# A change to a kernel

A Trainium2 kernel in Tile for eight cores. Each change is traced through the code before it is run; then its result is given, and at the end why.

## The inputs

From the reference program:

~~~python
D_MODEL = 1024
BATCH = 1
SEQ = 1024
DEPTH = 2
N_MIXERS = 2
N_ATTN_LAYERS = (DEPTH + 1) // 2
N_POOL_LAYERS = DEPTH // 2
GRID_W = 64
EPS = 1e-6
HEAD_DIM = 64
N_HEADS = D_MODEL // HEAD_DIM
N_KV_HEADS = 4
GQA_GROUP = N_HEADS // N_KV_HEADS
Q_BLOCK = 128
ROPE_THETA = 10000.0
ROPE_PAIRS = HEAD_DIM // 4
QKV_DIM = (N_HEADS + 2 * N_KV_HEADS) * HEAD_DIM
POOL_WINDOWS = (2, 4, 8, 16)
N_POOL_GROUPS = len(POOL_WINDOWS)
POOL_GROUP_W = D_MODEL // N_POOL_GROUPS
MEM_LEN = 256
X_HEADS = 4
X_HEAD_DIM = D_MODEL // X_HEADS
D_FF = 2816
CONV_W = 3
kernel_name = "hybrid_axial_gqa_pool_encoder"
_drawn_inputs = setup_float32
def setup_float32(seed: int = 0) -> dict:
    key = jax.random.key(0)
    ks = jax.random.split(key, 24)
    f32 = jnp.float32
    def nrm(k, shape, scale):
        return jax.random.normal(k, shape, f32) * scale
    def gain(k, shape):
        return 1.0 + 0.05 * jax.random.normal(k, shape, f32)
    na, nb = N_ATTN_LAYERS, N_POOL_LAYERS
    return {
        "x": nrm(ks[0], (BATCH, SEQ, D_MODEL), 1.0),
        "mem": nrm(ks[1], (BATCH, MEM_LEN, D_MODEL), 1.0),
        "attn_norm": gain(ks[2], (na, D_MODEL)),
        "attn_w_qkv": nrm(ks[3], (na, D_MODEL, QKV_DIM), D_MODEL ** -0.5),
        "attn_q_gain": gain(ks[4], (na, HEAD_DIM)),
        "attn_k_gain": gain(ks[5], (na, HEAD_DIM)),
        "attn_w_o": nrm(ks[6], (na, N_HEADS * HEAD_DIM, D_MODEL), (N_HEADS * HEAD_DIM) ** -0.5),
        "pool_norm": gain(ks[7], (nb, D_MODEL)),
        "pool_w": nrm(ks[8], (nb, N_POOL_GROUPS, POOL_GROUP_W, POOL_GROUP_W), POOL_GROUP_W ** -0.5),
        "pool_scale": gain(ks[9], (nb, D_MODEL)),
        "xattn_norm": gain(ks[10], (DEPTH, D_MODEL)),
        "mem_norm": gain(ks[11], (DEPTH, D_MODEL)),
        "xattn_w_q": nrm(ks[12], (DEPTH, D_MODEL, D_MODEL), D_MODEL ** -0.5),
        "xattn_w_kv": nrm(ks[13], (DEPTH, D_MODEL, 2 * D_MODEL), D_MODEL ** -0.5),
        "xattn_w_o": nrm(ks[14], (DEPTH, D_MODEL, D_MODEL), D_MODEL ** -0.5),
        "ffn_norm": gain(ks[15], (DEPTH, D_MODEL)),
        "ffn_w_up": nrm(ks[16], (DEPTH, D_MODEL, 2 * D_FF), D_MODEL ** -0.5),
        "ffn_conv_w": nrm(ks[17], (DEPTH, CONV_W, 2 * D_FF), CONV_W ** -0.5),
        "ffn_conv_b": nrm(ks[18], (DEPTH, 2 * D_FF), 0.02),
        "ffn_w_down": nrm(ks[19], (DEPTH, D_FF, D_MODEL), D_FF ** -0.5),
        "final_norm": gain(ks[20], (D_MODEL,)),
    }
def setup_float32(seed=0):
    import zlib
    import numpy as np
    out = dict(_drawn_inputs(seed))
    spreads = {}
    factors = {'attn_norm': 8.0,
     'attn_q_gain': 8.0,
     'attn_k_gain': 8.0,
     'xattn_norm': 7.677,
     'mem_norm': 5.33,
     'ffn_conv_b': 9.59,
     'pool_norm': 3.791,
     'pool_scale': 3.934,
     'ffn_norm': 3.691}
    for name, (base, spread) in spreads.items():
        noise = np.random.default_rng([zlib.crc32(name.encode()), seed]).standard_normal(out[name].shape)
        drawn = base * np.exp(spread * noise) if base else spread * noise
        out[name] = __import__('jax').numpy.asarray(drawn.astype(out[name].dtype))
    for name, factor in factors.items():
        out[name] = (out[name] * factor).astype(out[name].dtype)
    return out
def setup_inputs():
    return {k: jnp.asarray(v).astype(jnp.bfloat16) for k, v in setup_float32(0).items()}
~~~

## The kernel

This version passes the check below. Parts that the changes do not touch are left out, as marked.

~~~python
import ml_dtypes
import numpy as np
import concourse.tile as tile
import concourse.bass as bass
from concourse import mybir
from concourse.libnrt import PhysicalAddress, get_dma_mask_from_physical, logical_to_physical_core_id
AF = mybir.ActivationFunctionType
OP = mybir.AluOpType
AX = mybir.AxisListType
BF = mybir.dt.bfloat16
F16 = mybir.dt.float16
F32 = mybir.dt.float32
F32R = mybir.dt.float32r
PSUM = bass.MemoryType.PSUM
GRP = [list(range(8))]
S = 1024
# ... lines 17 to 31 left out
def _half_tables():
    full = np.zeros((4, S, S))
    t = np.arange(S)
    for g, w in enumerate(WINS):
        lo = np.clip(t - w // 2, 0, S)
# ... lines 37 to 56 left out
def kernel(tc, ins, outs):
    nc = tc.nc
    V, A, G, PE = nc.vector, nc.scalar, nc.gpsimd, nc.tensor
# ... lines 60 to 64 left out
    pid = nc.partition_id()
    from contextlib import ExitStack
    with ExitStack() as ctx:
        pool = lambda name, bufs=1, **kw: ctx.enter_context(tc.tile_pool(name=name, bufs=bufs, **kw))
        cp = pool("const")
        wk = pool("work")
        psum = {}
        psum_cm = tc.tile_pool(name="ps", bufs=1, space=PSUM)
        psum["p"] = psum_cm.__enter__()
        def ps(shape, dt=F32, name="p1"):
            return psum["p"].tile(shape, dt, name=name, tag="p1", bufs=4)
# ... lines 76 to 79 left out
        fp = pool("ffnw")
        mp = pool("mem")
        early = tc.tile_pool(name="early", bufs=1)
        ep = early.__enter__()
        h_idx = pid // 2
        m_idx = pid % 2
        table = [A.preload_act_table_set("natural_log_exp_and_others")]
        last_fn, last_copy = [None], [None]
        def after(inst, earlier):
            tc.add_manual_dep(inst.ins, earlier.ins.name,
# ... lines 90 to 109 left out
        for i, c0 in enumerate((1024, 0, 512)):
            w_ = ep.tile([128, 8, 512], BF, name=f"wqkv{i}", tag=f"wq{i}")
# ... lines 112 to 114 left out
            if i == 0:
                rope = cp.tile([128, 64], F32, name="rope")
                nc.sync.dma_start(out=rope[:], in_=rope_d[bass.ds(pid, 1), :, :].rearrange("o p f -> (o p) f"))
                idh = cp.tile([128, 128], F16, name="idh")
                nc.sync.dma_start(out=idh[:], in_=id_d[:, :])
                qkg = cp.tile([128, 128], BF, name="qkg")
                nc.sync.dma_start(out=qkg[:, 0:64], in_=ins["attn_q_gain"][0:1, :].to_broadcast([128, 64]))
                nc.sync.dma_start(out=qkg[:, 64:128], in_=ins["attn_k_gain"][0:1, :].to_broadcast([128, 64]))
        memb = mp.tile([128, 1024], BF, name="memb")
        nc.sync.dma_start(out=memb[:], in_=ins["mem"][0])
        grow = cp.tile([56, 128], BF, name="grow")
        for i, (nm, j) in enumerate([("pool_norm", 0), ("xattn_norm", 0), ("xattn_norm", 1),
                                     ("mem_norm", 0), ("mem_norm", 1), ("ffn_norm", 0), ("ffn_norm", 1)]):
# ... lines 128 to 139 stand in the diff
                              reason="transfer order")
        def dma(out, in_, gate):
            d = nc.sync.dma_start(out=out, in_=in_)
            if gate is not None:
                hold(d, gate)
        xw = {}
        def load_xw(l, gate, which=(1, 1, 1, 1)):
            kv = ins["xattn_w_kv"][l].rearrange("(k p) n -> p k n", p=128)
            srcs = (kv[:, :, bass.ds(h_idx * 256, 256)], kv[:, :, bass.ds(h_idx * 256 + 1024, 256)],
                    ins["xattn_w_q"][l].rearrange("(k p) n -> p k n", p=128),
                    ins["xattn_w_o"][l].rearrange("(k p) n -> p k n", p=128))
            for i in (0, 2, 1, 3):
                nm, src = ("xwk", "xwv", "xwq", "xwo")[i], srcs[i]
                if which[i]:
                    t = mp.tile([128, 2, 1024] if nm == "xwo" else [128, 8, 256], BF, name=nm)
                    xw[l, nm] = t
                    dma(t[:], src, gate)
# ... lines 157 to 161 left out
        def load_ffn(l, b, rp, gate=None):
            n = NB[b] * 128
            wg = rp.tile([128, 8, n], BF, name=f"wg{b}")
            dma(out=wg[:], in_=up_v[l][:, :, bass.ds(m_idx * 1408 + OFF[b] * 128, n)], gate=gate)
            wv = rp.tile([128, 8, n], BF, name=f"wv{b}")
            dma(out=wv[:], in_=up_v[l][:, :, bass.ds(m_idx * 1408 + (2816 + OFF[b] * 128), n)], gate=gate)
            ffw[l, b] = (wg, wv)
        wds = {}
        def load_wd(l, b, rp, gate=None):
# ... lines 171 to 181 stand in the diff
                for k in range(2):
                    tc.keep_in_program_order(G.tensor_tensor(
                        pws[:].rearrange("p (g k) n -> p g k n", k=2)[:, :, k, :],
                        pw[:].rearrange("p (g k) n -> p g k n", k=2)[:, :, k, :], pscl_v, op=OP.mult))
            return pws, products
        def warm(n, src=None):
            pt = ps([128, 512])
            src = half[:, 0:512] if src is None else src
            for _ in range(n):
                tc.keep_in_program_order(PE.matmul(pt[:], src[:, 0:128], src, start=True, stop=True))
# ... lines 192 to 198 left out
        pt = ps([128, 8], BF)
        PE.transpose(pt[:], grow0[:], idb[0:8, 0:8])
        V.tensor_copy(ga[:], pt[:])
        gains = {}
# ... lines 203 to 218 left out
        def rstd(src):
            sq = wk.tile([128, 1024], BF, name="sq")
            ss = wk.tile([128, 3], F32, name="ss2", bufs=2)
            for n in range(2):
                A.activation(sq[:, n * 512:(n + 1) * 512], src[:, n * 512:(n + 1) * 512], AF.Square, accum_out=ss[:, n:n + 1])
            V.tensor_scalar(ss[:, 2:3], ss[:, 0:1], 1.0 / 1024, 1e-6, op0=OP.mult, op1=OP.add)
            ln = wk.tile([128, 1], F32, name="ln", bufs=2)
            tabled(A.activation(ln[:], ss[:, 1:2], AF.Ln, bias=ss[:, 2:3], scale=1.0 / 1024))
            r = wk.tile([128, 1], F32, name="rs", bufs=2)
            tabled(A.activation(r[:], ln[:], AF.Exp, scale=-0.5))
            return r
        def add_x(px, first=None):
            x16 = wk.tile([128, 1024], F16, name="x16")
            for n in range(2):
# ... lines 233 to 239 stand in the diff
                    if first is not None:
                        last = tc.keep_in_program_order(G.tensor_tensor(x32[:, sl], x32[:, sl], first[:, sl], op=OP.add))
                    else:
                        last = V.tensor_tensor(x32[:, sl], px[n], x32[:, sl], op=OP.add)
                        after(last, last16)
                return last
            return x16, update
        def gained(dst, pt, gain, hf, nv):
            if nv:
                V.tensor_tensor(dst[:, hf * 4:hf * 4 + nv], pt[:, 0:nv],
                                gain[:, hf * 4:hf * 4 + nv].unsqueeze(2).to_broadcast([128, nv, 128]), op=OP.mult)
            for c in range(nv, 4):
                c8 = hf * 4 + c
                last_copy[0] = A.activation(dst[:, c8], pt[:, c, :], AF.Copy, scale=gain[:, c8:c8 + 1])
# ... lines 254 to 262 left out
        for hf in range(2):
# ... lines 264 to 272 left out
        idf = cp.tile([128, 128], F32R, name="idf")
        V.tensor_copy(idf[:], idh[:])
        rt = {}
        for i, nm in enumerate("qk"):
            gq = qkg[:, i * 64:(i + 1) * 64].rearrange("p (a t f) -> p a t f", a=2, t=2)
            c_ = rope[:, 0:32].rearrange("p (a f) -> p a f", a=2)
            s_ = rope[:, 32:64].rearrange("p (a f) -> p a f", a=2)
# ... lines 280 to 301 left out
        def rope_apply(src, H, nm, dst, eng=None):
# ... lines 303 to 312 left out
            if eng is not None:
                cpy = ep.tile([128, H, 64], F32, name="rcpy", tag="e2a")
                A.copy(cpy[:], src)
                src = cpy[:]
# ... lines 317 to 340 left out
            for i, d in enumerate(dst):
                sl = slice(i * 4, i * 4 + 4)
# ... lines 343 to 348 left out
        with tc.manual_schedule(engines={mybir.EngineType.PE}):
# ... lines 350 to 358 left out
            for g in range(4):
                PE.matmul(pt[:, g, :], k16[:, g, :], idf[:], start=True, stop=True)
            V.tensor_copy(ktm[:], pt[:])
            q_proj(0, 9, 16)
            q_proj(1)
        KT = ep.tile([128, 8, 512], F32R, name="KT")
        Vall = ep.tile([128, 8, 260], F16, name="Vall")
        G.memset(KT[64:128].bitcast(F32), 1.0)
        with tc.collective(replica_groups=GRP, shared_outs=[KT[0:64], Vall[:]], sems=1) as cc:
            (sem,) = cc.sems
# ... lines 369 to 384 stand in the diff
        AB = cp.tile([128, 2, 8, 1024], F16, name="AB")
        mem_out = {}
# ... lines 387 to 413 stand in the diff
                pt = ps([128, 4, 128])
                for c in range(4):
# ... lines 416 to 434 stand in the diff
            if w == "a":
                dst = AB[:, 0]
                inc = cc.remote_dma_broadcast_einops(dst.rearrange("p c (R m) -> p c R m", m=128), mem_out[l][w][:],
                                                     remote_sem=sem, repeat="R p c m -> S p c R m")
            else:
                dst = AB[:, 1]
                inc = cc.remote_dma_broadcast_einops(dst, mem_out[l][w][:], remote_sem=sem, repeat="R p f -> S p R f")
            return lambda: cc.wait_inc(sem, inc, acquire=[dst])
        KTv = KT[:].rearrange("p R (g f) -> p R g f", g=4)
# ... lines 444 to 446 left out
        def wo_tr(gg):
            oT = oTs[gg] = wk.tile([128, 2, 128], F16, name=f"oT{gg}")
            pt = ps([128, 2, 128], F16)
            for c in range(2):
                PE.transpose(pt[:, c, :], o16s[gg][:, c * 128:(c + 1) * 128], idh[:])
            V.tensor_copy(oT[:], pt[:])
        def wo_mm(gg):
            for n in range(2):
                for c in range(2):
                    PE.matmul(px[n], oTs[gg][:, c], wo[n][:, gg * 2 + c], start=(gg == 0 and c == 0), stop=(gg == 3 and c == 1))
        wo_v = ins["attn_w_o"][0].rearrange("(k p) n -> p k n", p=128)
        wo = []
        for n in range(2):
# ... lines 460 to 481 stand in the diff
            for R in range(a, b):
                pt = ps([128, 512])
                PE.matmul(pt[:], KTv[:, R, g, :], qa[g][:], start=True, stop=True)
                nexp[0] = A.activation(PTs[g][:, R, :], pt[:], AF.Exp)
        def pv(g):
            po = ps([128, 4, 65])
            for h in range(4):
                for R in range(8):
                    PE.matmul(po[:, h, :], PTs[g][:, R, h * 128:(h + 1) * 128], Vv[:, R, g, :], start=(R == 0), stop=(R == 7))
            rc = wk.tile([128, 4], F32, name="rc", bufs=2)
            V.reciprocal(rc[:], po[:, :, 64])
            o16 = ep.tile([128, 256], F16, name="o16", bufs=4)
            o16s.append(o16)
            V.tensor_tensor(o16[:].rearrange("p (h d) -> p h d", h=4), po[:, :, 0:64],
# ... lines 496 to 502 stand in the diff
                pt = ps([128, 88], BF)
                PE.transpose(pt[:], cwt[l][:], idb[0:88, 0:88])
                V.tensor_copy(cw[:, l, :], pt[:])
        def gather(w):
            with tc.collective(replica_groups=GRP, shared_outs=[AB[:, 0 if w == "a" else 1]], sems=1) as cc:
                send_ab(cc, cc.sems[0], 0, w)()
        with tc.manual_schedule(engines={mybir.EngineType.PE}):
            qT(0)
            load_gains()
            m()
# ... lines 513 to 565 stand in the diff
            load_ffn(0, 0, fp, nexp[0])
            load_wd(0, 0, fp)
            px = [ps2(f"px{n}")[:, 0:512] for n in range(2)]
            wo_tr(0)
            p2(3, 2, 4)
            wo_tr(1)
            wo_mm(0)
            p2(3, 4, 6)
            pv(2)
            wo_mm(1)
            p2(3, 6, 8)
            m1()
            wo_tr(2)
            m1()
            pv(3)
            wo_mm(2)
            load_cw()
# ... lines 583 to 590 stand in the diff
        psum_cm.__exit__(None, None, None)
        psum["p"] = pool("ps2", space=PSUM)
# ... lines 593 to 611 stand in the diff
                    pt = ps([128, 4, 128], F16)
# ... lines 613 to 620 stand in the diff
                        PE.matmul(pSs[n][:], hT[:, k], AB[:, 0, k, n * 512:(n + 1) * 512], start=(k == 0), stop=(k == 7))
                nm = wk.tile([128, 8], F32, name="nm")
                P = wk.tile([128, 4, 256], F16, name="P")
                sm = wk.tile([128, 4], F32, name="sm")
# ... lines 625 to 668 stand in the diff
            return d
        def ffn(l, x16, update, fill=()):
            hal = fw.tile([16, 1024], F16, name="hal")
            hp = fw.tile([128, 1024], F16, name="hp")
            rp = fw.tile([128, 1], F32, name="rp")
            rh = fw.tile([16, 1], F32, name="rh")
            rx = fw.tile([128, 1024], F16, name="rx")
            gain = gains[f"f{l}"]
            HT = fw.tile([128, 8, 261], F16, name="HT")
# ... lines 678 to 685 left out
            def up(j, a, b, start, stop):
                wg, wv = ffw[l, min(j // 3, 3)]
                r = j - 3 * min(j // 3, 3)
                for i, w_ in enumerate((wg, wv)):
                    if start:
                        pus[j, i] = ps([128, 261], name="pu")
                    for k in range(8):
                        PE.matmul(pus[j, i][:, a:b], w_[:, k, r * 128:(r + 1) * 128], HT[:, k, a:b],
                                  start=(start and k == 0), stop=(stop and k == 7))
                    if stop and not start:
# ... lines 696 to 713 stand in the diff
                cc.wait_inc(s2, 16, acquire=[rp[:]])
                cc.wait_inc(s3, i3, acquire=[rh[:]])
                dgo = scaled_id(r, "dgo")
                norm_T(x16, dgo, HT[:, :, 1:129])
# ... lines 718 to 731 stand in the diff
                pt = psa("ht")[:, 0:32].rearrange("p (c f) -> p c f", c=8)
                for c in range(8):
                    PE.matmul(pt[:, c, :], hal[:, c * 128:(c + 1) * 128], hs[:], start=True, stop=True)
# ... lines 735 to 753 stand in the diff
                def down(j, i, n):
                    y, wd, r = ys[j]
                    PE.matmul(acc[i][n][:], y[:, i, :], wd[:, r, n * 512:(n + 1) * 512],
                              start=(j == 0), stop=(j == 10 and i == 1))
                for j in range(11):
# ... lines 759 to 765 stand in the diff
                        pu = pus[j, i][:, 0:260].rearrange("p (i t) -> p i t", i=2)
                        t0 = fw.tile([128, 2, 128], F32, name=f"t0{i}", bufs=2)
                        A.activation(t0[:], pu[:, :, 1:129], AF.Identity, bias=cw[:, l, 66 + m:67 + m], scale=cw[:, l, 22 + m:23 + m])
                        t1 = fw.tile([128, 2, 128], F32, name=f"t1{i}", bufs=2)
                        V.scalar_tensor_tensor(t1[:], pu[:, :, 0:128], cw[:, l, m:m + 1], t0[:], op0=OP.mult, op1=OP.add)
                        t2 = fw.tile([128, 2, 128], F32, name=f"t2{i}", bufs=2)
                        V.scalar_tensor_tensor(t2[:], pu[:, :, 2:130], cw[:, l, 44 + m:45 + m], t1[:], op0=OP.mult, op1=OP.add)
                        ts.append(t2)
                    sg = fw.tile([128, 2, 128], F32, name="sg", bufs=2)
                    tabled(A.activation(sg[:], ts[0][:], AF.Silu))
                    y = fw.tile([128, 2, 128], BF, name="y", bufs=11)
                    V.tensor_tensor(y[:], sg[:], ts[1][:], op=OP.mult)
                    ys.append((y, wd, r))
                    if j >= 2:
                        down(j - 2, 1, 0)
                        down(j - 2, 1, 1)
                tx = [fw.tile([128, 512], F16, name=f"tx{n}") for n in range(2)]
                for n in range(2):
                    down(9, 1, n)
                    down(10, 1, n)
# ... lines 786 to 798 stand in the diff
                for n in range(2):
                    sl = slice(n * 512, (n + 1) * 512)
                    V.tensor_tensor(x32[:, sl], acc0[n], x32[:, sl], op=OP.add)
        def poolmix(x16, update):
            hal = wk.tile([128, 1024], F16, name="phal", tag="big")
            rh = fw.tile([128, 1], F32, name="prh")
            r = rstd(x16)
            with tc.collective(replica_groups=GRP, shared_outs=[hal[:], rh[:]], sems=2) as cc:
                s0, s1 = cc.sems
                ends = ((0, 64, 0, 8), (64, 128, 120, 128))
                i0 = sum([cc.remote_dma_broadcast_einops(hal[a:b], x16[c:d], remote_sem=s0, repeat="R p f -> S (R p) f")
                          for a, b, c, d in ends])
                i1 = sum([cc.remote_dma_broadcast_einops(rh[a:b], r[c:d], remote_sem=s1, repeat="R p f -> S (R p) f")
                          for a, b, c, d in ends])
                cc.wait_inc(s0, i0, acquire=[hal[:]])
                cc.wait_inc(s1, i1, acquire=[rh[:]])
            bands = []
            for i, rr in enumerate((r, rh)):
# ... lines 817 to 819 left out
                if i == 0:
                    update()
            with tc.manual_schedule(engines={mybir.EngineType.PE}):
                pts = [ps([128, 4, 128]) for _ in range(2)]
                warm(9)
                for src, o in ((x16, 0), (hal, 1)):
                    for c in range(8):
                        PE.matmul(pts[c // 4][:, c % 4, :], src[:, c * 128:(c + 1) * 128], bands[o][:, c // 2 * 128:c // 2 * 128 + 128],
                                  start=(o == 0 and c % 4 == 0), stop=(o > 0 and c % 4 == 3))
# ... lines 829 to 853 stand in the diff
                rank = arm.logical % 8
                phys = lambda r: logical_to_physical_core_id(arm.logical - rank + r, arm.node_id_4, trn_type="TRN2")
                if rank:
                    dst = phys(0)
                    pa = PhysicalAddress.from_phys(dst)
                    for n in range(2):
                        cc.remote_dma(fin[:, rank, n * 512:(n + 1) * 512], of[n][:], remote_sem=cc.sems[n], pid=pa.pnc,
                                      routing_id=pa.rid, dma_engine_mask=get_dma_mask_from_physical(arm.pa.phys, dst))
                else:
                    cc.wait_entry_barrier(synchronizes=[])
                    inc = sum(bin(get_dma_mask_from_physical(phys(r), phys(0))).count("1") for r in range(1, 8))
                    for n in range(2):
                        cc.wait_inc(cc.sems[n], inc, acquire=[fin[:, 1:8, n * 512:(n + 1) * 512]])
        ov = out[0].rearrange("(r p) f -> p r f", p=128)
        with tc.If(pid == 0):
            for n in range(2):
                sl = slice(n * 512, (n + 1) * 512)
                nc.scalar.dma_start(out=ov[:, 0, sl], in_=of[n][:])
            for n in range(2):
                sl = slice(n * 512, (n + 1) * 512)
                nc.sync.dma_start(out=ov[:, 1:8, sl], in_=fin[:, 1:8, sl])
~~~

## The check

Each version is built for the chip and then run in the instruction-level simulator with its race detector on. The run must end, and the outputs must be finite and agree with the reference within bounds. A version can fail by a data race, a semaphore race, a deadlock, NaN or inf, wrong values, a read of memory that it has not written, or a refusal by the build. The simulator fills memory that was never written with NaN and refuses most reads of bytes that still belong to an earlier tile. Tile gives a tile its slot at its first write; tiles of one tag take their slots in the order in which the code first writes them, while other ready work may be reordered; a deadlock over slots is found when the kernel is built.

## Change 1, to the kernel above

~~~diff
--- before.py
+++ after.py
@@ -128,12 +128,6 @@
             nc.sync.dma_start(out=grow[i * 8:(i + 1) * 8, :], in_=ins[nm][j].rearrange("(c p) -> c p", p=128))
         half = cp.tile([128, 1032], F16, name="half")
         nc.sync.dma_start(out=half[:], in_=half_d[bass.ds(pid, 1), :, :].rearrange("o p f -> (o p) f"))
-        cwt = [cp.tile([88, 128], BF, name=f"cwt{l}") for l in range(2)]
-        for l in range(2):
-            for t in range(4):
-                src = ins["ffn_conv_w"][l, t] if t < 3 else ins["ffn_conv_b"][l]
-                src = src.rearrange("(g c p) -> g c p", g=2, p=128)[:, bass.ds(m_idx * 11, 11), :]
-                nc.sync.dma_start(out=cwt[l][t * 22:t * 22 + 22, :], in_=src)
         def hold(dma, inst):
             tc.add_manual_dep(dma.ins, inst.ins.name,
                               mybir.DependencyInfo(mybir.DependencyClass.Sync, mybir.DependencyReason.DATA),
@@ -171,11 +165,11 @@
             wd = rp.tile([128, NB[b], 1024], BF, name=f"wd{b}")
             dma(out=wd[:], in_=dn_v[l][:, OFF[b]:OFF[b] + NB[b], :], gate=gate)
             wds[l, b] = wd
-        def late_consts():
+        def late_consts(gate):
             pscl = mp.tile([128, 1024], BF, name="pscl", tag="xwq")
-            nc.sync.dma_start(out=pscl[:], in_=ins["pool_scale"][0:1, :].to_broadcast([128, 1024]))
+            dma(out=pscl[:], in_=ins["pool_scale"][0:1, :].to_broadcast([128, 1024]), gate=gate)
             pw = mp.tile([128, 8, 256], BF, name="pw", tag="xwk")
-            nc.sync.dma_start(out=pw[:], in_=ins["pool_w"][0].rearrange("g (k p) n -> p (g k) n", p=128))
+            dma(out=pw[:], in_=ins["pool_w"][0].rearrange("g (k p) n -> p (g k) n", p=128), gate=gate)
             pws = cp.tile([128, 8, 256], F16, name="pws")
             pscl_v = pscl[:].rearrange("p (g n) -> p g n", g=4)
             def products():
@@ -233,7 +227,7 @@
                 sl = slice(n * 512, (n + 1) * 512)
                 last16 = V.tensor_tensor(x16[:, sl], px[n], (first or x32)[:, sl], op=OP.add)
                 if first is not None:
-                    A.copy(x32[:, sl], px[n])
+                    A.copy(x32[:, (1 - n) * 512:(2 - n) * 512], px[1 - n])
             def update():
                 for n in range(2):
                     sl = slice(n * 512, (n + 1) * 512)
@@ -369,16 +363,18 @@
             i2 = cc.remote_dma_broadcast_einops(Vall[:], vmine[:].rearrange("p g f -> p (g f)"), remote_sem=sem, repeat="R p f -> S p R f")
             i1 = cc.remote_dma_broadcast_einops(KT[0:64], ktm[:].rearrange("p g f -> p (g f)"), remote_sem=sem, repeat="R p f -> S p R f")
             cc.wait_inc(sem, i1 + i2, acquire=[KT[0:64], Vall[:]])
-        q16 = [ep.tile([128, 4, 65], F32R, name=f"q16{g}") for g in range(4)]
+        q16 = [ep.tile([128, 4, 128], F32R, name=f"q16{g}") for g in range(4)]
         qa = [ep.tile([128, 4, 128], F32R, name=f"qa{g}") for g in range(4)]
         for g in range(4):
-            G.memset(q16[g][:, :, 64:65].bitcast(F32), 0.0)
-            G.memset(qa[g][64:128].bitcast(F32), 0.0)
+            G.memset(q16[g][:, :, 65:128].bitcast(F32), 0.0)
         for n in range(2):
             rq = rope_apply(pq[n][:, 0:512].rearrange("p (h d) -> p h d", h=8), 8, "q",
                             [q16[n * 2 + i][:, :, 0:64] for i in range(2)], G if n else None)
             if n == 0:
-                load_xw(0, rq)
+                load_xw(0, rq, (1, 0, 1, 0))
+                KU = fp.tile([128, 4, 384], F32R, name="KU", tag="wg0")
+                nc.sync.dma_start(out=KU[64:128].bitcast(F32), in_=KT[0:64, 4:8, 128:512].bitcast(F32))
+                load_xw(0, rq, (0, 1, 0, 1))
         rm = rstd_of(memb[:], 1024, "m")
         hm = mp.tile([128, 1024], F16, name="hm")
         A.activation(hm[:], memb[:], AF.Copy, scale=rm[:])
@@ -387,27 +383,31 @@
         def mem_side(l):
             res = mem_out[l] = {}
             mT = mp.tile([128, 8, 128], F16, name="mT")
+            if l:
+                yield
             transposed(hm, gains[f"m{l}"], mT, 4 * l)
             yield
-            def proj(w_, d_, eng):
+            def proj(w_):
                 pt = ps([128, 2, 128])
                 for b in range(2):
                     for k in range(8):
                         PE.matmul(pt[:, b, :], xw[l, w_][:, k, b * 128:(b + 1) * 128], mT[:, k, :], start=(k == 0), stop=(k == 7))
-                eng(d_[:], pt[:])
+                return pt
             kT = mp.tile([128, 2, 128], F16, name="xkT")
             vT = mp.tile([128, 2, 128], F16, name="xvT")
-            proj("xwk", kT, V.tensor_copy if l else A.copy)
+            pt = proj("xwk")
+            if l:
+                yield
+            (V.tensor_copy if l else A.copy)(kT[:], pt[:])
             yield
             wqT = mp.tile([128, 2, 1024], BF, name="wqT")
             for b in range(2):
                 pt = ps([128, 1024], BF)
                 for k in range(8):
                     PE.transpose(pt[:, k * 128:(k + 1) * 128], xw[l, "xwq"][:, k, b * 128:(b + 1) * 128], idb[:])
-                if l == 0:
-                    A.copy(wqT[:, b, :], pt[:])
-                else:
-                    V.tensor_copy(wqT[:, b, :], pt[:])
+                if l:
+                    yield
+                (V.tensor_copy if l else A.copy)(wqT[:, b, :], pt[:])
                 yield
             am = cp.tile([128, 8, 128], F16, name=f"am{l}")
             for hf in range(2):
@@ -416,19 +416,31 @@
                     for b in range(2):
                         PE.matmul(pt[:, c, :], wqT[:, b, (hf * 4 + c) * 128:(hf * 4 + c + 1) * 128], kT[:, b, :],
                                   start=(b == 0), stop=(b == 1))
+                if l:
+                    yield
                 V.scalar_tensor_tensor(am[:, hf * 4:hf * 4 + 4, :], pt[:], 1.0 / 16,
                                        gains[f"x{l}"][:, hf * 4:hf * 4 + 4].unsqueeze(2).to_broadcast([128, 4, 128]),
                                        op0=OP.mult, op1=OP.mult)
                 res["a"] = am
                 yield
-            proj("xwv", vT, A.copy)
+            pt = proj("xwv")
+            if l:
+                yield
+            A.copy(vT[:], pt[:])
             yield
             bm = cp.tile([128, 1024], F16, name=f"bm{l}")
+            pts = []
             for n in range(2):
                 pt = ps([128, 512])
+                pts.append(pt)
                 for b in range(2):
                     PE.matmul(pt[:], vT[:, b, :], xw[l, "xwo"][:, b, n * 512:(n + 1) * 512], start=(b == 0), stop=(b == 1))
-                (V.tensor_copy if l == 0 else A.copy)(bm[:, n * 512:(n + 1) * 512], pt[:])
+                if l and n == 0:
+                    continue
+                if l:
+                    yield
+                for nn in range(n + 1) if l else (n,):
+                    (A.copy if l else V.tensor_copy)(bm[:, nn * 512:(nn + 1) * 512], pts[nn][:])
                 res["b"] = bm
                 yield
         def send_ab(cc, sem, l, w):
@@ -460,22 +472,34 @@
             w_ = ep.tile([128, 8, 512], BF, name=f"wo{n}", tag=f"wq{n}")
             nc.sync.dma_start(out=w_[:], in_=wo_v[:, :, n * 512:(n + 1) * 512])
             wo.append(w_)
+        cwt = [cp.tile([88, 128], BF, name=f"cwt{l}") for l in range(2)]
+        for l in range(2):
+            for t in range(4):
+                src = ins["ffn_conv_w"][l, t] if t < 3 else ins["ffn_conv_b"][l]
+                src = src.rearrange("(g c p) -> g c p", g=2, p=128)[:, bass.ds(m_idx * 11, 11), :]
+                nc.sync.dma_start(out=cwt[l][t * 22:t * 22 + 22, :], in_=src)
         pos, PTs, nexp = {}, {}, [None]
         def qT(g):
-            pt = ps([64, 4, 128])
+            pt = ps([128, 4, 128])
             for h in range(4):
-                PE.matmul(pt[:, h, :], q16[g][:, h, 0:64], idf[:], start=True, stop=True)
-            (V.tensor_copy if g == 0 else A.copy)(qa[g][0:64], pt[:])
+                for lo in (0, 64) if g else (0,):
+                    PE.matmul(pt[lo:lo + 64, h, :], q16[g][:, h, 0:64], idf[:], start=True, stop=True)
+            if g:
+                A.copy(qa[g][:], pt[:])
+            else:
+                V.tensor_copy(qa[g][0:64], pt[0:64])
         def p1(g, h):
             pS = ps2("pS")
             for n in range(2):
-                PE.matmul(pS[:, n * 512:(n + 1) * 512], qa[g][:, h, :], KTv[:, n * 4:n * 4 + 4, g, :], start=True, stop=True)
+                lo = 64 if n and g else 0
+                PE.matmul(pS[:, n * 512:(n + 1) * 512], qa[g][lo:lo + 64, h, :],
+                          KU[64:128, :, g * 128 - 128:g * 128] if lo else KTv[0:64, n * 4:n * 4 + 4, g, :], start=True, stop=True)
             V.tensor_reduce(q16[g][:, h, 64:65], pS[:], axis=AX.X, op=OP.max, negate=True)
         def MT(g):
-            pt = ps([65, 4, 128])
+            pt = ps([128, 4, 128])
             for h in range(4):
                 PE.matmul(pt[:, h, :], q16[g][:, h, :], idf[:], start=True, stop=True)
-            (V.tensor_copy if g == 3 else A.copy)(qa[g][64:65], pt[64:65])
+            (V.tensor_copy if g == 3 else A.copy)(qa[g][64:128], pt[64:128])
         def p2(g, a, b):
             if a == 0:
                 PTs[g] = ep.tile([128, 8, 512], F16, name="PT", tag="PT" if g % 2 == 0 else "wq2")
@@ -496,7 +520,9 @@
                             rc[:].unsqueeze(2).to_broadcast([128, 4, 64]), op=OP.mult)
         mem0, mem1 = mem_side(0), mem_side(1)
         m = lambda: next(mem0)
-        m1 = lambda: next(mem1)
+        def m1():
+            next(mem1)
+            next(mem1)
         cw = cp.tile([128, 2, 88], F32, name="cw")
         def load_cw():
             for l in range(2):
@@ -513,53 +539,53 @@
             p1(0, 0)
             qT(1)
             p1(0, 1)
+            m()
             p1(0, 2)
             m()
             p1(0, 3)
             load_xw(1, None, (1, 0, 0, 0))
+            m()
             p1(1, 0)
-            m()
+            load_xw(1, None, (0, 0, 1, 0))
+            qT(2)
             p1(1, 1)
             MT(0)
-            qT(2)
+            m()
             p1(1, 2)
             p2(0, 0, 2)
             p1(1, 3)
             p2(0, 2, 4)
+            m()
+            gather("a")
             p1(2, 0)
             p2(0, 4, 6)
-            m()
+            qT(3)
             p1(2, 1)
-            load_xw(1, None, (0, 0, 1, 0))
             MT(1)
             p2(0, 6, 8)
             p1(2, 2)
-            qT(3)
+            p2(1, 0, 2)
+            p1(2, 3)
+            p2(1, 2, 4)
             m()
-            p1(2, 3)
-            p2(1, 0, 2)
-            m()
-            gather("a")
+            load_xw(1, None, (0, 1, 0, 0))
             p1(3, 0)
-            p2(1, 2, 4)
+            p2(1, 4, 6)
             p1(3, 1)
             MT(2)
-            p2(1, 4, 6)
+            p2(1, 6, 8)
+            m()
             p1(3, 2)
-            p2(1, 6, 8)
-            p1(3, 3)
             pv(0)
             p2(2, 0, 2)
             m()
-            load_xw(1, None, (0, 1, 0, 0))
+            load_xw(1, None, (0, 0, 0, 1))
+            gather("b")
+            p1(3, 3)
             p2(2, 2, 4)
             pv(1)
-            m()
             p2(2, 4, 6)
             MT(3)
-            m()
-            load_xw(1, None, (0, 0, 0, 1))
-            gather("b")
             p2(2, 6, 8)
             m1()
             p2(3, 0, 2)
@@ -583,8 +609,6 @@
             wo_tr(3)
             m1()
             wo_mm(3)
-            m1()
-            m1()
         x32 = cp.tile([128, 1024], F32, name="x32")
         x16, update = add_x(px, xb)
         update()
@@ -593,19 +617,20 @@
         early.__exit__(None, None, None)
         lp = pool("late")
         fw = pool("ffnwork")
-        pws, products = late_consts()
         load_ffn(0, 1, lp)
         load_wd(0, 1, lp)
-        load_ffn(0, 2, lp)
         fing = cp.tile([128, 1024], BF, name="fing")
         def more_weights(gate):
+            load_ffn(0, 2, lp, gate)
             load_wd(0, 2, lp, gate)
             load_ffn(0, 3, lp, gate)
             load_wd(0, 3, lp, gate)
-            nc.sync.dma_start(out=fing[:], in_=ins["final_norm"][:].unsqueeze(0).to_broadcast([128, 1024]))
+            dma(out=fing[:], in_=ins["final_norm"][:].unsqueeze(0).to_broadcast([128, 1024]), gate=gate)
+            pool_w.extend(late_consts(gate))
             for b in range(2):
                 load_ffn(1, b, fp if b == 0 else lp)
-        def xattn(x16, update):
+        pool_w = []
+        def xattn(x16, update, fill=None):
             with tc.manual_schedule(engines={mybir.EngineType.PE, mybir.EngineType.DVE, mybir.EngineType.Activation}):
                 hT = wk.tile([128, 8, 128], F16, name="hT")
                 for hf in range(2):
@@ -613,8 +638,12 @@
                     for c in range(4):
                         PE.transpose(pt[:, c, :], x16[:, (hf * 4 + c) * 128:(hf * 4 + c + 1) * 128], idh[:])
                     (V.tensor_copy if hf else A.copy)(hT[:, hf * 4:hf * 4 + 4, :], pt[:])
+                if fill:
+                    next(fill)
                 r = rstd(x16)
                 update()
+                if fill:
+                    next(fill)
                 pSs = [psa(f"pS{n}") for n in range(2)]
                 for n in range(2):
                     for k in range(8):
@@ -625,44 +654,57 @@
                 rc = wk.tile([128, 4], F32, name="rcx")
                 dg = wk.tile([128, 4, 128], F16, name="dg")
                 px = [psa(f"px{n}") for n in range(2)]
-                PTx = [wk.tile([128, 4, 128], F16, name=f"PTx{n}") for n in range(2)]
-                def softmax(n):
+                PTx = [wk.tile([128, 2, 128], F16, name=f"PTx{h}") for h in range(4)]
+                pts = {}
+                def maxes(n):
                     V.tensor_reduce(nm[:, n * 2:n * 2 + 2], pSs[n][:].rearrange("p (h m) -> p h m", h=2),
                                     axis=AX.X, op=OP.max, negate=True)
                     V.tensor_scalar(nm[:, 4 + n * 2:6 + n * 2], nm[:, n * 2:n * 2 + 2], r[:], None, op0=OP.mult)
-                    for h4 in (n * 2, n * 2 + 1):
-                        A.activation(P[:, h4], pSs[n][:, (h4 % 2) * 256:(h4 % 2 + 1) * 256], AF.Exp,
-                                     bias=nm[:, 4 + h4:5 + h4], scale=r[:], accum_out=sm[:, h4:h4 + 1])
-                        V.reciprocal(rc[:, h4:h4 + 1], sm[:, h4:h4 + 1])
-                        V.tensor_scalar(dg[:, h4], idh[:], rc[:, h4:h4 + 1], None, op0=OP.mult)
-                    pt = ps([128, 4, 128])
-                    def turn():
-                        for c in range(4):
-                            h4, mc = n * 2 + c // 2, c % 2
-                            PE.matmul(pt[:, c, :], P[:, h4, mc * 128:(mc + 1) * 128], dg[:, h4], start=True, stop=True)
-                    return turn, lambda: (V.tensor_copy if n else A.copy)(PTx[n][:], pt[:])
-                def pvx(n, i):
-                    for k in range(4):
-                        PE.matmul(px[i][:], PTx[n][:, k], AB[:, 1, n * 4 + k, i * 512:(i + 1) * 512],
-                                  start=(n == 0 and k == 0), stop=(n == 1 and k == 3))
-                turn, evac = softmax(0)
-                turn()
-                evac()
-                turn, evac = softmax(1)
+                def exps(h):
+                    A.activation(P[:, h], pSs[h // 2][:, (h % 2) * 256:(h % 2 + 1) * 256], AF.Exp,
+                                 bias=nm[:, 4 + h:5 + h], scale=r[:], accum_out=sm[:, h:h + 1])
+                    G.tensor_scalar(dg[:, h], idh[:], sm[:, h:h + 1], None, op0=OP.divide)
+                def turn(h):
+                    pts[h] = ps([128, 2, 128])
+                    for c in range(2):
+                        PE.matmul(pts[h][:, c, :], P[:, h, c * 128:(c + 1) * 128], dg[:, h], start=True, stop=True)
+                def pvx(h, i):
+                    for k in range(2):
+                        PE.matmul(px[i][:], PTx[h][:, k], AB[:, 1, h * 2 + k, i * 512:(i + 1) * 512],
+                                  start=(h == 0 and k == 0), stop=(h == 3 and k == 1))
+                maxes(0)
+                exps(0)
+                exps(1)
+                turn(0)
+                A.copy(PTx[0][:], pts[0][:])
+                maxes(1)
+                if fill:
+                    next(fill)
+                turn(1)
+                A.copy(PTx[1][:], pts[1][:])
+                exps(2)
+                exps(3)
                 pvx(0, 0)
-                turn()
-                evac()
                 pvx(0, 1)
                 pvx(1, 0)
+                turn(2)
+                V.tensor_copy(PTx[2][:], pts[2][:])
                 pvx(1, 1)
+                turn(3)
+                A.copy(PTx[3][:], pts[3][:])
+                if fill:
+                    next(fill)
+                pvx(2, 0)
+                pvx(2, 1)
+                pvx(3, 0)
+                pvx(3, 1)
             return add_x([t[:] for t in px])
-        def to_partner(cc, dst, src, sem, dst2=None, src2=None):
+        def to_partner(cc, *moves):
             for arm in tc.SwitchCoreId([mybir.EngineType.Pool], n=128):
                 pa = PhysicalAddress.from_phys(arm.pa.phys ^ 1)
-                for d, s_ in ((dst, src), (dst2, src2)):
-                    if d is not None:
-                        cc.remote_dma(d, s_, remote_sem=sem, pid=pa.pnc, routing_id=pa.rid,
-                                      dma_engine_mask=get_dma_mask_from_physical(arm.pa.phys, arm.pa.phys ^ 1))
+                for dst, src, sem in moves:
+                    cc.remote_dma(dst, src, remote_sem=sem, pid=pa.pnc, routing_id=pa.rid,
+                                  dma_engine_mask=get_dma_mask_from_physical(arm.pa.phys, arm.pa.phys ^ 1))
         def scaled_id(r, name):
             d = fw.tile([128, 128], F16, name=name)
             V.tensor_scalar(d[:], idh[:], r[:], None, op0=OP.mult)
@@ -696,18 +738,19 @@
                         V.tensor_copy(pus[j, i][:, 0:1], pus[j, i][:, 260:261])
             stack = ExitStack()
             cc = stack.enter_context(tc.collective(
-                replica_groups=GRP, shared_outs=[hal[:], hp[:], rp[:], rh[:]] + ([rx[:]] if l else []), sems=4 + l))
+                replica_groups=GRP, shared_outs=[hal[:], hp[:], rp[:], rh[:]] + ([rx[:]] if l else []), sems=4 + 2 * l))
             s0, s1, s2, s3 = cc.sems[:4]
             with tc.manual_schedule(engines={mybir.EngineType.PE, mybir.EngineType.DVE, mybir.EngineType.Activation}):
                 r = rstd(x16)
                 update()
                 if fill:
                     next(fill)
+                    next(fill)
                 else:
                     warm(5)
-                to_partner(cc, hp[:], x16[:], s1)
+                to_partner(cc, (hp[:], x16[:], s1))
                 i0 = cc.remote_dma_broadcast_einops(hal[:], x16[0::127], remote_sem=s0, repeat="R p f -> S (R p) f")
-                to_partner(cc, rp[:], r[:], s2)
+                to_partner(cc, (rp[:], r[:], s2))
                 i3 = cc.remote_dma_broadcast_einops(rh[:], r[0::127], remote_sem=s3, repeat="R p f -> S (R p) f")
                 cc.wait_inc(s1, 16, acquire=[hp[:]])
                 cc.wait_inc(s0, i0, acquire=[hal[:]])
@@ -718,14 +761,19 @@
                 if l == 0:
                     more_weights(last_copy[0])
                 else:
-                    for b in range(1, 4):
-                        load_wd(1, b, lp, last_copy[0])
+                    load_wd(1, 1, lp, last_copy[0])
+                    load_wd(1, 2, lp, last_copy[0])
+                    load_ffn(1, 3, lp, last_copy[0])
+                    load_wd(1, 3, lp, last_copy[0])
+                if fill:
+                    next(fill)
+                else:
+                    warm(2)
                 dgp = scaled_id(rp, "dgp")
                 norm_T(hp, dgp, HT[:, :, 131:259])
                 hs = fw.tile([16, 4], F16, name="hs")
                 V.tensor_scalar(hs[:], half[0:16, 1024:1028], rh[:], None, op0=OP.mult)
                 if fill:
-                    next(fill)
                     next(fill)
                 switch_table("silu_and_others", last_copy[0])
                 up(0, 1, 129, True, False)
@@ -735,19 +783,17 @@
                 V.tensor_tensor(HT2[:, :, :, 0::129], pt.rearrange("p c (i t) -> p c i t", i=2),
                                 gain.unsqueeze(2).unsqueeze(3).to_broadcast([128, 8, 2, 2]), op=OP.mult)
                 V.tensor_tensor(HT[:, :, 260], pt[:, :, 0], gain, op=OP.mult)
-                up(1, 1, 129, True, False)
                 up(0, 129, 261, False, True)
-                up(1, 129, 261, False, True)
             if l == 0:
                 stack.close()
-                cc = stack.enter_context(tc.collective(replica_groups=GRP, shared_outs=[rx[:], AB[:]], sems=3))
-                s3, s4 = cc.sems[1:]
+                cc = stack.enter_context(tc.collective(replica_groups=GRP, shared_outs=[rx[:], AB[:]], sems=4))
+                s3, s4 = cc.sems[2:]
                 wa = send_ab(cc, s3, 1, "a")
                 wb = send_ab(cc, s4, 1, "b")
                 wa()
                 wb()
-                products()
-            s2 = cc.sems[0 if l == 0 else 4]
+                pool_w[1]()
+            sx = cc.sems[0:2] if l == 0 else cc.sems[4:6]
             with stack:
                 acc = [[psa(f"acc{i}{n}") for n in range(2)] for i in range(2)]
                 ys = []
@@ -759,7 +805,7 @@
                     b, r = min(j // 3, 3), j - 3 * min(j // 3, 3)
                     wd = wds[l, b]
                     ts = []
-                    if j > 1:
+                    if j > 0:
                         up(j, 0, 260, True, True)
                     for i in range(2):
                         m = j + 11 * i
@@ -786,13 +832,20 @@
                 A.copy(tx[0][:], acc[1][0][:])
                 V.tensor_copy(tx[1][:], acc[1][1][:])
                 switch_table("natural_log_exp_and_others")
-                to_partner(cc, rx[:, 0:512], tx[0][:], s2, rx[:, 512:1024], tx[1][:])
+                rxh = [rx[:, n * 512:(n + 1) * 512] for n in range(2)]
+                to_partner(cc, *[(rxh[n], tx[n][:], sx[n]) for n in range(2)])
                 for n in range(2):
+                    cc.wait_inc(sx[n], 16, acquire=[rxh[n]])
+                def received(n):
+                    PE.matmul(acc[0][n][:], idh[:], rxh[n], start=False, stop=True)
+                with tc.manual_schedule(engines={mybir.EngineType.PE}):
                     for j in range(11):
-                        down(j, 0, n)
-                cc.wait_inc(s2, 32, acquire=[rx[:]])
-                for n in range(2):
-                    PE.matmul(acc[0][n][:], idh[:], rx[:, n * 512:(n + 1) * 512], start=False, stop=True)
+                        down(j, 0, 0)
+                    for j in range(11):
+                        if j == 8:
+                            received(0)
+                        down(j, 0, 1)
+                    received(1)
                 acc0 = [t[:] for t in acc[0]]
                 if l == 0:
                     return add_x(acc0)
@@ -829,25 +882,28 @@
                 px = [psa(f"px{n}") for n in range(2)]
                 mT = wk.tile([128, 8, 128], F16, name="hT")
                 for hf in range(2):
-                    gained(mT, pts[hf], gains["pool"], hf, (4, 2)[hf])
+                    gained(mT, pts[hf], gains["pool"], hf, (4, 0)[hf])
                 for g in range(4):
                     for k in range(2):
-                        PE.matmul(px[g // 2][:, (g % 2) * 256:(g % 2 + 1) * 256], mT[:, g * 2 + k], pws[:, g * 2 + k, :], start=(k == 0), stop=(k == 1))
+                        PE.matmul(px[g // 2][:, (g % 2) * 256:(g % 2 + 1) * 256], mT[:, g * 2 + k], pool_w[0][:, g * 2 + k, :], start=(k == 0), stop=(k == 1))
             return add_x([t[:] for t in px])
-        x16, update = xattn(x16, lambda: None)
+        x16, update = xattn(x16, lambda: None, mem1)
         x16, update = ffn(0, x16, update, mem1)
         x16, upd = poolmix(x16, update)
         done = []
         x16, update = xattn(x16, lambda: done.append(upd()))
-        for b in (2, 3):
-            load_ffn(1, b, lp, done[0])
+        load_ffn(1, 2, lp, done[0])
         load_wd(1, 0, fp, done[0])
         ffn(1, x16, update)
-        r = rstd(x32[:])
-        of = [fw.tile([128, 512], BF, name=f"of{n}") for n in range(2)]
-        for n in range(2):
-            sl = slice(n * 512, (n + 1) * 512)
-            V.scalar_tensor_tensor(of[n][:], x32[:, sl], r[:], fing[:, sl], op0=OP.mult, op1=OP.mult)
+        with tc.manual_schedule(engines={mybir.EngineType.DVE, mybir.EngineType.Activation}):
+            r = rstd(x32[:])
+            xg = fw.tile([128, 1024], F32, name="xg")
+            of = [fw.tile([128, 512], BF, name=f"of{n}") for n in range(2)]
+            for n in range(2):
+                sl = slice(n * 512, (n + 1) * 512)
+                V.tensor_tensor(xg[:, sl], x32[:, sl], fing[:, sl], op=OP.mult)
+            A.activation(of[0][:], xg[:, 0:512], AF.Copy, scale=r[:])
+            V.tensor_scalar(of[1][:], xg[:, 512:1024], r[:], None, op0=OP.mult)
         fin = AB[:, 0].bitcast(BF)
         with tc.collective(replica_groups=GRP, shared_outs=[fin], sems=2) as cc:
             for arm in tc.SwitchCoreId([mybir.EngineType.Pool], n=512):
~~~

### Trace

1. Hunks in order:
- `cwt` loads move below the `wo` loads. `late_consts` takes a gate.
- `add_x` swaps the half that `A.copy` handles.
- `q16` grows from 65 to 128 columns; the `qa` memset goes; `KU` (tag `wg0`) is added; `load_xw(0)` is split.
- `mem_side(1)` gets extra yields.
- `qT`, `p1` and `MT` use partitions 64:128; the `m`, `m1` and load order is changed.
- `load_ffn(0, 2)` and the pool constants go into `more_weights`.
- `xattn` becomes per head, with `fill`.
- `to_partner` takes moves; semaphores become 4+2l and 4.
- `up(1)` moves into the loop; the receive is split in two.
- `gained` becomes (4, 0); the layer-1 loads move; the tail uses `xg`.

2. Does a generator run out, or finish too late? For l=0 the yields are 1 (mT), 2 (xwk), 3 and 4 (wqT), 5 and 6 (am), 7 (xwv), 8 and 9 (bm). The new order has nine `m()`. `gather("a")` follows the sixth, where both halves of `am` exist. `gather("b")` follows the ninth. The l=1 loads of xwk, xwq, xwv and xwo come after steps 3, 4, 7 and 9, each past the last read of the old tile.

3. For l=1 the yields are 1; 2; 3, 4; 5 to 8 (wqT); 9 to 12 (am); 13, 14 (xwv); 15, 16 (bm). Four `m1()` calls give 8. `xattn` takes four, reaching 12. `ffn` takes two, one and one, reaching 16. No StopIteration occurs, and bm is copied at the sixteenth, before `send_ab(cc, s4, 1, "b")`. For n=0 `continue` skips the copy, and `range(n + 1)` at n=1 copies both halves.

4. Is a `p1` PSUM slot held across a yield able to block the four-slot tag? Step 8 has evacuated wqT, so nothing is held at `psum_cm.__exit__`. In `xattn` the tiles in order are hf0, hf1, am0, turn0, am1, turn1, turn2, turn3. am0 is read at the second `next`, before turn0. am1 is held through turn1 to turn3, which leaves three slots for three tiles; turn0's is freed by `A.copy(PTx[0]...)`. In `ffn`, step 15 holds two across `norm_T(hp, ...)`. That body is left out, but two slots remain. `up(0)` comes after step 16. No cycle shows.

5. Heads: `qT(0)` writes `qa[0][0:64]` only. `p1(0, h)` has `lo=0` and reads `qa[0][0:64]` against `KTv[0:64]`, so the removed zeros are not needed. `MT(0)` then writes 64:128 before `p2(0, ...)` reads all rows. In `MT`, columns 65:128 of q16 are zeroed by `G.memset`, column 64 by `tensor_reduce`. Rows 65:127 of qa are therefore 0 and row 64 is -max; with KT rows 64:128 at 1.0 the sum is QK - max, as intended.

6. For g=1..3, `qT` writes both halves of `pt`: for h=0, outputs at partitions 0:64 and 64:128, disjoint quadrants and nothing accumulates. `p1(1, h)` at n=1 reads `qa[1][64:128]` and `KU[64:128, :, 0:128]`; for g=3, 256:384. KU holds KT columns 128:512 of R 4:8, so the values match. Row tile 0 writes columns 0:512 of pS and row tile 64 writes 512:1024. The Trainium skill's PSUM page makes different row tiles in one bank an error; fp32 512 columns is one 2 KiB bank each, so the two are in different banks. `MT(1)` overwrites 64:128 after `p1(1, 3)`: `MT(1)` follows `p1(2, 1)`.

7. Is F32R legal at column tile 64? The Trainium skill places the output's start partition at 0/32/64/96, which 64 meets; it notes that float32r forces col_grp without saying this is refused. An open build risk, without a line that shows a failure.

8. KU slot: 4*384*4 = 6144 bytes. `up` indexes three 128-column blocks per wg, so with n = 384 wg0 takes 8*384*2 = 6144. `load_ffn(0, 0, fp, nexp[0])` comes after `p1(3, 3)`, KU's last read. The KU DMA reads KT after `cc.wait_inc(... acquire=[KT[0:64], ...])`, and is a plain copy on SP.

9. Space: q16 adds 4*(2048-1040) = 4032 bytes in `early`; xg adds 4096 in `ffnwork`. The totals cannot be formed.

10. `add_x`: n=0 copies px[1], n=1 copies px[0]; both halves of x32 are written before `update`.

11. `xattn` numerics: `exps(h)` uses nm column 4+h, written by `maxes(h // 2)`. dg = idh / sm is the same diagonal as before; idh, sm and dg are SBUF, so Pool may touch them. `pvx(h, i)` uses AB row h*2+k, equal to the old n*4+k. start is at h=0,k=0 and stop at h=3,k=1, and each px bank sees h in order. The manual streams: turn(0) needs Pool's dg, which needs exps(0), all earlier; `A.copy(PTx[1])` precedes exps(2), which needs `maxes(1)` earlier on DVE. `rc` is now never written or read.

12. Semaphores: l=0 opens a collective with sems=4; `s3, s4` are 2 and 3, `sx` 0 and 1. For l=1 there are six; sx is 4 and 5. One transfer each, wait 16, matching the single-transfer `s1` wait; separate semaphores prevent one half filling the other's count.

13. Receive: `received(0)` runs after all eleven `down(j, 0, 0)`, and `received(1)` last. Both sends depend on acc[1] only, so neither partner waits on the other's receive. acc[0][n] has start at j=0 and stop at `received`.

14. `up(1, 0, 260, True, True)` now runs with j=1: HT columns 0 to 259 are complete through `HT2[..., 0::129]`, as j=2 needs. The 260-to-0 copy belongs to j=0 only.

15. Loads: pscl and pw reuse xwq and xwk, whose l=1 readers ended by step 8, before `more_weights`. `pool_w` is filled there before `pool_w[1]()` and `pool_w[0]`. `ffw[1,3]` and wd 1 to 3 are set inside `ffn(1)` before use; blocks 0 to 2 are set earlier. cwt is loaded before `load_cw()`.

16. Tail: xg is written on DVE before the ACT Copy with `scale=r[:]` and the DVE `tensor_scalar`; both halves of `of` are produced.

17. No fault was found. The riskiest new access is `p1` on partitions 64:128, closed by `A.copy(qa[g][:], pt[:])` and the KU load. The remaining risk is a build refusal over space or the F32R tile. The forecast is a pass.

Verdict before the run: it passes the check (chance of passing: 77 in 100).

### Result

The version was refused by the build.

~~~text
AssertionError: tensor_scalar on nc.gpsimd: op0=divide and op1=bypass must each be one of bypass, add, subtract, mult, max, min, is_equal, is_gt, is_ge, is_le, is_lt, the Pool engine's TENSOR_SCALAR op set (neuron-cc: NCC_IXCG966 "Instruction engine check failed (Pool)"; a bit-vector op pair is a Vector-engine-only form there, NCC_IBIR766). not_equal and the bit-vector ops run on nc.vector.tensor_scalar; divide, pow, mod and abs_max on neither engine's tensor_scalar
~~~

## Trying a fix

The message refuses a `tensor_scalar` on `nc.gpsimd` whose op0 is divide and op1 is bypass. Divide is outside Pool's listed set, and the message adds that it runs on neither engine's `tensor_scalar`. The only printed line with that pair is in `exps(h)`: `G.tensor_scalar(dg[:, h], idh[:], sm[:, h:h + 1], None, op0=OP.divide)`; the `None` gives the bypass. The change wrote it in place of `V.reciprocal` into `rc` and a multiply by `rc`, and left `rc` allocated but unused. A repair can supply 1/`sm` before the diagonal is scaled, with listed ops only in Pool's `tensor_scalar`. Moving the divide to `V` would be refused too. `V.reciprocal` into column h of `rc`, then `OP.mult` on `G`, keeps the scaling on Pool as the change intended. No other printed line uses divide.

~~~diff
--- before.py
+++ after.py
@@ -664,5 +664,6 @@
                     A.activation(P[:, h], pSs[h // 2][:, (h % 2) * 256:(h % 2 + 1) * 256], AF.Exp,
                                  bias=nm[:, 4 + h:5 + h], scale=r[:], accum_out=sm[:, h:h + 1])
-                    G.tensor_scalar(dg[:, h], idh[:], sm[:, h:h + 1], None, op0=OP.divide)
+                    V.reciprocal(rc[:, h:h + 1], sm[:, h:h + 1])
+                    G.tensor_scalar(dg[:, h], idh[:], rc[:, h:h + 1], None, op0=OP.mult)
                 def turn(h):
                     pts[h] = ps([128, 2, 128])
~~~

Mult and bypass are both in the listed set, and `rc` was already allocated, so no space is added. In the manual DVE order the reciprocals for heads 0 and 1 precede `maxes(1)`, and those for 2 and 3 precede the `PTx[2]` copy; each waits only for its own earlier exponential, so no cycle forms. The refusal came while the kernel was being built, so SBUF space, the F32R matmuls at partition 64 and races remain untested behind it. Chance of passing: 72 in 100.

The patched version was refused by the build.

~~~text
(Matmult: I-436)Source Kernel "test_kernel:timed_kernel"File "kernel.py",line 486 [INTERNAL_ERROR] [NCC_IXCG864] ISA check failed - Please open a support ticket at https:/issues/new. You may also be able to obtain more information using the 'XLA_IR_DEBUG' and 'XLA_HLO_DEBUG' environment variables.
~~~

### A second try, on top of the first

The first fault is gone: Pool's divide is no longer refused, and a fault behind it now shows. The message names a Matmult, I-436, that fails the ISA check at line 486, and gives no operand. Counted from the hunk header, 486 is the `PE.matmul` in `qT`. At `lo` 64, for g of 1 to 3, the change aims its F32R product at `pt[64:128]`. The Trainium skill's PSUM page has float32r matmuls force col_grp=0xf, all four column groups, which an output starting at partition 64 most likely contradicts. Step 7 left this open. To keep `p1`'s upper-row half, the repair must fill both halves of `qa[g]` without that output. One transpose into partitions 0:64, copied twice by ScalarE, does so and keeps `p1`'s upper-row half. `MT` and `p1` outputs start at partition 0.

~~~diff
--- before.py
+++ after.py
@@ -483,8 +483,8 @@
             pt = ps([128, 4, 128])
             for h in range(4):
-                for lo in (0, 64) if g else (0,):
-                    PE.matmul(pt[lo:lo + 64, h, :], q16[g][:, h, 0:64], idf[:], start=True, stop=True)
+                PE.matmul(pt[0:64, h, :], q16[g][:, h, 0:64], idf[:], start=True, stop=True)
             if g:
-                A.copy(qa[g][:], pt[:])
+                for lo in (0, 64):
+                    A.copy(qa[g][lo:lo + 64], pt[0:64])
             else:
                 V.tensor_copy(qa[g][0:64], pt[0:64])
~~~

Every `qT` output now starts at partition 0, the form the passing kernel used, and both halves of `qa[g]` receive the same values before `p1`. No space is added. Two risks weigh: a ScalarE copy that reads partitions 0:64 and writes 64:128, and the F32R product in `p1` whose operands start at partition 64, a row placement the build may also refuse. Timing faults could still be hidden behind the compile step. Chance of passing: 66 in 100.

The patched version passed the check.

The run confirms that both refusals are gone and that `p1` with operands at partition 64 builds and passes; the patched version was not run on a chip. The patches cure the faults for the check. They give up Pool's division, now a reciprocal on Vector and a multiply on Pool, and TensorE's write of the upper half, now a second ScalarE copy. The shifted copy was tested only together with the rest.

## Why change 1 failed

Two rules decide the case. The first comes from the build's message: a Pool `tensor_scalar` takes only the listed operations, and divide runs on neither engine's `tensor_scalar`. Before the change, `V.reciprocal` and a multiply on Vector kept to that.

The second shows once the first is mended. An F32R matmul whose output starts at partition 64 did not pass the ISA check. The message names no operand; the Trainium skill's statement that float32r matmuls force all column groups makes the output's start the likely reason. The last run supports this: with every `qT` output at partition 0 the version passes, while `p1` still reads F32R operands that start at partition 64. Before the change `qT` wrote a 64-partition tile from partition 0, and `MT` wrote 65 partitions from 0.

On a chip. The build refuses this version, so no program exists and nothing reaches a chip.

On a chip. The build refuses this version, so no program exists and nothing reaches a chip.

The trace in hindsight. Step 11 went wrong. It wrote "dg = idh / sm is the same diagonal as before; idh, sm and dg are SBUF, so Pool may touch them." The arithmetic and the memory were checked; that Pool's `tensor_scalar` accepts divide was assumed. The diff gave the cue: it put a new operation on a new engine, while the Pool calls printed elsewhere are `G.memset` and `G.tensor_tensor` with mult or add. The same step saw that `rc` had become unused, the trace of the dropped reciprocal, and drew nothing from it.

Step 7 asked the right question and stopped short. It noted that float32r forces col_grp, saw no statement that an output at partition 64 is refused, and left an open build risk. The second refusal fell on that line. No printed line of the passing kernel placed an F32R output at partition 64, so the form had no support. Step 17 named the F32R tile as a remaining risk rightly, but left out the divide and still forecast a pass. The yield count of 16 in step 3 recounts correctly, and the patched version passes with the order of steps 3 and 4 unchanged.

To carry over. When a change moves an instruction to another engine, gives it a new ALU operation or places its output at a new start partition, check that the target engine's instruction accepts that form for its dtype, besides checking the operands' memories and the arithmetic; by the first message divide is refused in `tensor_scalar` on both Pool and Vector, and an F32R matmul output at partition 64 that no passing line supports is a reason to lower the forecast.
